# A change to a kernel

A Trainium2 kernel in Tile for eight cores. Each change is traced through the code before it is run; then its result is given, and at the end why.

## The inputs

From the reference program:

~~~python
D_MODEL = 1024
BATCH = 1
SEQ = 512
DEPTH = 1
MIX_WIDTH = D_MODEL
ATTN_WIDTH = D_MODEL // 2
HGRN_WIDTH = MIX_WIDTH - ATTN_WIDTH
DIFF_HEADS = 4
DIFF_VDIM = ATTN_WIDTH // DIFF_HEADS
DIFF_QK = DIFF_VDIM // 2
Q_BLOCK = 128
HGRN_HEADS = 4
HGRN_DIM = HGRN_WIDTH // HGRN_HEADS
HGRN_CHUNK = 64
PEER_HEADS = 8
N_KEYS = 128
N_EXPERTS = N_KEYS * N_KEYS
PEER_TOPK = 16
PEER_QDIM = 256
PEER_QHALF = PEER_QDIM // 2
PEER_TOKEN_BLOCK = 128
N_MOD = 6
EPS = 1e-6
SPLIT_SIZES = [DIFF_HEADS * 2 * DIFF_QK, DIFF_HEADS * 2 * DIFF_QK, ATTN_WIDTH,
               HGRN_WIDTH, HGRN_WIDTH, HGRN_WIDTH, HGRN_WIDTH]
IN_COLS = sum(SPLIT_SIZES)
SPLIT_POINTS = [int(v) for v in np.cumsum(SPLIT_SIZES)[:-1]]
kernel_name = "hybrid_diffattn_hgrn2_peer_block"
_drawn_inputs = setup_float32
def setup_float32(seed: int = 0) -> dict:
    key = jax.random.key(0)
    ks = jax.random.split(key, 20)
    f32 = jnp.float32
    D = D_MODEL
    nrm = lambda k, shp, s: jax.random.normal(k, shp, f32) * s
    gain = lambda k, shp: 1.0 + 0.02 * jax.random.normal(k, shp, f32)
    return {
        "x": nrm(ks[0], (BATCH, SEQ, D), 1.0),
        "c": nrm(ks[1], (BATCH, D), 1.0),
        "w_ada": nrm(ks[2], (DEPTH, D, N_MOD * D), 0.5 * D ** -0.5),
        "b_ada": nrm(ks[3], (DEPTH, N_MOD * D), 0.02),
        "g_pre_mix": gain(ks[4], (DEPTH, D)),
        "g_post_mix": gain(ks[5], (DEPTH, D)),
        "g_pre_ffn": gain(ks[6], (DEPTH, D)),
        "g_post_ffn": gain(ks[7], (DEPTH, D)),
        "w_in": nrm(ks[8], (DEPTH, D, IN_COLS), D ** -0.5),
        "lam_qk": nrm(ks[9], (DEPTH, 4, DIFF_QK), 0.1),
        "g_diff_sub": gain(ks[10], (DEPTH, DIFF_VDIM)),
        "lb_theta": nrm(ks[11], (DEPTH + 1, HGRN_WIDTH), 0.1),
        "g_hgrn_out": gain(ks[12], (DEPTH, HGRN_DIM)),
        "w_out": nrm(ks[13], (DEPTH, MIX_WIDTH, D), MIX_WIDTH ** -0.5),
        "w_pq": nrm(ks[14], (DEPTH, D, PEER_HEADS * PEER_QDIM), D ** -0.5),
        "sub_keys": nrm(ks[15], (DEPTH, PEER_HEADS, 2, N_KEYS, PEER_QHALF), PEER_QHALF ** -0.5),
        "expert_u": nrm(ks[16], (DEPTH, N_EXPERTS, D), D ** -0.5),
        "expert_v": nrm(ks[17], (DEPTH, N_EXPERTS, D), D ** -0.5),
    }
def setup_float32(seed=0):
    import zlib
    import numpy as np
    out = dict(_drawn_inputs(seed))
    spreads = {}
    factors = {'g_post_ffn': 8.0, 'lam_qk': 3.484, 'lb_theta': 4.566, 'g_hgrn_out': 3.08}
    for name, (base, spread) in spreads.items():
        noise = np.random.default_rng([zlib.crc32(name.encode()), seed]).standard_normal(out[name].shape)
        drawn = base * np.exp(spread * noise) if base else spread * noise
        out[name] = __import__('jax').numpy.asarray(drawn.astype(out[name].dtype))
    for name, factor in factors.items():
        out[name] = (out[name] * factor).astype(out[name].dtype)
    return out
def setup_inputs():
    return {k: jnp.asarray(v).astype(jnp.bfloat16) for k, v in setup_float32(0).items()}
~~~

## The kernel

This version passes the check below. Parts that the changes do not touch are left out, as marked.

~~~python
import contextlib
import ml_dtypes
import numpy as np
import concourse.bass as bass
import concourse.tile as tile
from concourse import mybir
from concourse.kernels.custom_comms.mesh import tile_mesh_einops_device
F32 = mybir.dt.float32
BF = mybir.dt.bfloat16
U32 = mybir.dt.uint32
U8 = mybir.dt.uint8
F16 = mybir.dt.float16
F32R = mybir.dt.float32r
ET = mybir.EngineType
ACTF = mybir.ActivationFunctionType
ALU = mybir.AluOpType
AX = mybir.AxisListType
GRP = [list(range(8))]
ALL = ("core_a", "core_b", "hbm")
LNEXP = "natural_log_exp_and_others"
EPS = 1e-6
def input_shard_spec():
    return {
        "c": (None, ALL),
        "w_ada": (None, ALL, None),
        "lb_theta": (None, ("core_b", "hbm")),
        "expert_u": (None, ALL, None),
        "expert_v": (None, ALL, None),
    }
def _consts():
    p = np.arange(128)
    ident = np.eye(128, dtype=np.float32)
    iota = np.broadcast_to(np.arange(128, dtype=np.float32), (128, 128))
    causal = np.where(p[None, :] > p[:, None], np.float32(-1e30), np.float32(0))
    blk = (p[:, None] // 8 == p[None, :] // 8).astype(np.float32)
    s, t = (p % 32)[:, None], np.arange(32)[None, :]
    diag = (s == t).astype(np.float32)
    masks = [((s // (2 * m) == t // (2 * m)) & ((s // m) % 2 == 0) & ((t // m) % 2 == 1)).astype(np.float32) for m in (1, 2, 4, 8, 16)]
    return np.concatenate([ident, iota, causal, blk, diag] + masks, axis=1).astype(ml_dtypes.bfloat16)
def kernel(tc, ins, outs):
    nc = tc.nc
    V, S, G, T = nc.vector, nc.scalar, nc.gpsimd, nc.tensor
    PS = bass.MemoryType.PSUM
    out = outs[0]
    def mm(o, l, r, start, stop, **kw):
        T.matmul(o, lhsT=l, rhs=r, start=start, stop=stop, **kw)
    def tt(eng, o, a, b, op):
        eng.tensor_tensor(out=o, in0=a, in1=b, op=op)
    def ts(eng, o, i, s1, op0, s2=None, op1=None):
        kw = {} if op1 is None else {"op1": op1}
        eng.tensor_scalar(out=o, in0=i, scalar1=s1, scalar2=s2, op0=op0, **kw)
    def act(o, i, f, **kw):
        S.activation(out=o, in_=i, func=f, **kw)
    def cp(eng, o, i):
        if eng is S:
            S.activation(out=o, in_=i, func=ACTF.Copy)
        else:
            eng.tensor_copy(out=o, in_=i)
    MUL, ADD, SUB = ALU.mult, ALU.add, ALU.subtract
    pid_sp = nc.sync.partition_id()
    pid = nc.partition_id()
    pid4 = pid // 4
    with contextlib.ExitStack() as es:
        cst = es.enter_context(tc.tile_pool(name="cst", bufs=1))
        psp = es.enter_context(tc.tile_pool(name="psp", bufs=1, space=PS))
        banks = [psp.tile([128, 512], F32, name=f"bk{i}") for i in range(8)]
        def bk(i):
            return banks[i][:]
        def bkb(i):
            return banks[i][:].bitcast(BF)
        es.enter_context(tc.manual_schedule(engines={ET.PE, ET.Activation, ET.DVE, ET.SP}))
        ctab = nc.inline_tensor(_consts(), name="ctab")
        cbf = cst.tile([128, 704], BF, name="cbf")
        identb = cbf[:, 0:128]
        iotab = cbf[:, 128:256]
        causb = cbf[:, 256:384]
        identf = cst.tile([128, 128], F32, name="identf")
        blkones = cst.tile([128, 128], F32, name="blkones")
        lmask = cst.tile([128, 5, 32], U8, name="lmask")
        onesr = cst.tile([128, 128], F32R, name="onesr")
        onesf = cst.tile([128, 128], F32, name="onesf")
        epsb = cst.tile([128, 1], F32, name="epsb")
        mhalf = cst.tile([128, 4], F32, name="mhalf")
        vecs = cst.tile([128, 84], F32, name="vecs")
        mod = cst.tile([128, 48], F32, name="mod")
        A1 = cst.tile([128, 8], F32, name="A1")
        G1 = cst.tile([128, 8], F32, name="G1")
        A2 = cst.tile([128, 8], F32, name="A2")
        G2 = cst.tile([128, 8], F32, name="G2")
        lam = cst.tile([128, 1], F32, name="lam")
        lbc = cst.tile([128, 5], F32, name="lbc")
        UT = cst.tile([128, 8, 2048], BF, name="UT")
        keyT = cst.tile([128, 16, 128], BF, name="keyT")
        xoT = cst.tile([128, 8, 64], F32, name="xoT")
        x1T = cst.tile([128, 8, 64], F32, name="x1T")
        qhl = cst.tile([128, 16, 2, 64], BF, name="qhl")
        h2hl = cst.tile([128, 2, 8, 64], BF, name="h2hl")
        h2all = cst.tile([128, 8, 8, 64], BF, name="h2all")
        x1t = cst.tile([128, 4, 128], F32, name="x1t")
        G2t = cst.tile([128, 128], F32, name="G2t")
        wout = cst.tile([128, 8, 1024], BF, name="wout")
        wpq = cst.tile([128, 8, 2048], BF, name="wpq")
        tm = cst.tile([128, 5, 128], F32, name="tm")
# ... lines 104 to 106 left out
        V.tensor_copy(out=onesr[:], in_=onesf[:])
        with contextlib.ExitStack() as ea:
            pa = ea.enter_context(tc.tile_pool(name="pa", bufs=1))
            wz = pa.tile([128, 128], BF, name="wz")
            G.memset(wz[:], 0.0)
            cc = pa.tile([128, 1], BF, name="cc")
            wada = pa.tile([128, 6144], BF, name="wada")
            xt = pa.tile([128, 4, 1024], BF, name="xt")
            rows = pa.tile([84, 128], BF, name="rows")
            lqb = pa.tile([128, 4, 64], BF, name="lqb")
            win = pa.tile([128, 8, 4, 128], BF, name="win")
            xo = pa.tile([64, 1024], BF, name="xo")
            keys = pa.tile([128, 16, 128], BF, name="keys")
            mp_a = pa.tile([128, 16], F32, name="mp_a")
            mp_b = pa.tile([128, 32], F32, name="mp_b")
            cs = pa.tile([128, 8, 64], F16, name="cs")
            cr = pa.tile([128, 8, 64], F16, name="cr")
# ... lines 124 to 127 left out
            for i in range(2):
                dma(out=wada[:, 1024 * i:1024 * i + 1024], in_=ins["w_ada"][0, :, 1024 * i:1024 * i + 1024])
            for i in range(4):
                (dma2 if i % 2 else dma)(out=xt[:, i, :], in_=ins["x"][0, i * 128:(i + 1) * 128, :])
            col0 = (pid_sp % 4) * 128 + (pid_sp // 4) * 1536
            def load_win(j):
                dma(out=win[:, :, j, :], in_=ins["w_in"][0, :, bass.ds(col0 + j * 512, 128)].rearrange("(k p) c -> p k c", p=128))
# ... lines 135 to 142 left out
            cf = pa.tile([128, 4], F32, name="cf")
            chl = pa.tile([128, 2], BF, name="chl")
# ... lines 145 to 151 left out
            def modcols(ps, lo, js):
                for j in js:
                    mm(ps[:, j, :], wada[:, (lo + j) * 128:(lo + j + 1) * 128], chl[:], True, True)
            def modsum(mr, lo, n):
                V.tensor_reduce(out=mod[:, lo:lo + n], in_=mr[:].rearrange("p r f -> p f r"), axis=AX.X, op=ADD)
                tt(V, mod[:, lo:lo + n], mod[:, lo:lo + n], vecs[:, lo:lo + n], ADD)
            def warm(n):
                for _ in range(n):
                    mm(bk(7)[:, 384:512], wz[:], wz[:], True, True)
# ... lines 161 to 165 left out
            mr_a = pa.tile([128, 8, 16], F32, name="mr_a")
            tile_mesh_einops_device(tc, mr_a[:], mp_a[:], repeat="R P F -> S P R F", replica_groups=GRP)
            uq = [pa.tile([128, 2, 1024], BF, name="uq", bufs=4) for _ in range(8)]
            def load_u(i):
                dma(out=uq[i][:], in_=ins["expert_u"][0, 256 * i:256 * i + 256, :].rearrange("(b p) d -> p b d", p=128))
# ... lines 171 to 177 left out
            for i in range(2):
                dma(out=wout[:, 4 * i:4 * i + 4, :], in_=ins["w_out"][0, 512 * i:512 * i + 512, :].rearrange("(k p) d -> p k d", p=128))
            def load_pq(i):
                dma(out=wpq[:, :, 512 * i:512 * i + 512], in_=ins["w_pq"][0, :, 512 * i:512 * i + 512].rearrange("(k p) d -> p k d", p=128))
            dma(out=keys[:], in_=ins["sub_keys"][0, :, :, :, :].rearrange("h j n d -> n (h j) d"))
            dma(out=xo[:], in_=ins["x"][0, bass.ds(pid_sp * 64, 64), :])
            load_pq(0)
            ssq = pa.tile([128, 4], F32, name="ssq")
            rst = pa.tile([128, 4], F32, name="rst")
            sqj = pa.tile([128, 1024], BF, name="sqj")
            dgh = pa.tile([128, 4, 128], BF, name="dgh")
            dgl = pa.tile([128, 4, 128], BF, name="dgl")
            sqv = pa.tile([128, 1024], BF, name="sqv")
# ... lines 191 to 197 left out
            for i in range(4):
                ts(V, dgh[:, i, :], identf[:], rst[:, i:i + 1], MUL)
            for i in range(4):
                V.scalar_tensor_tensor(out=dgl[:, i, :], in0=identf[:], scalar=rst[:, i:i + 1], in1=dgh[:, i, :], op0=MUL, op1=SUB)
# ... lines 202 to 204 left out
            XB = (0, 1, 2, 3, 6, 7, 0, 1)
            def xtr(k, i):
                o = bk(XB[k])[:, i * 128:(i + 1) * 128]
                mm(o, xt[:, i, k * 128:(k + 1) * 128], dgh[:, i, :], True, False)
                mm(o, xt[:, i, k * 128:(k + 1) * 128], dgl[:, i, :], False, True)
# ... lines 210 to 214 left out
            hh = pa.tile([128, 8, 512], F16, name="hh")
# ... lines 216 to 225 left out
            for k in range(8):
                mm(bk(7), win[:, k, 3, :], hh[:, k, :], k == 0, k == 7)
            for i in range(4):
                for k in range(8):
                    mm(bk(6)[:, i * 128:(i + 1) * 128], hh[:, k, i * 128:(i + 1) * 128], win[:, k, 2, :], k == 0, k == 7)
            lqp = pa.tile([128, 2, 64], F32, name="lqp")
            lqs = pa.tile([128, 2], F32, name="lqs")
# ... lines 233 to 250 left out
            gate = pa.tile([128, 512], F32, name="gate")
            vv = pa.tile([128, 4, 128], F32, name="vv")
            def utr(e, bank, eng):
                up = bkb(bank).rearrange("p (a b) -> p a b", b=128)
                for k in range(8):
                    T.transpose(up[:, k, :], uq[e // 2][:, e % 2, k * 128:(k + 1) * 128], identb)
                cp(eng, UT[:, :, e * 128:(e + 1) * 128], up)
            xf32 = xt[:].rearrange("p a b -> p (a b)").bitcast(F32)
            hf32 = hh[:].rearrange("p a b -> p (a b)").bitcast(F32)
            with tc.If(pid4 < 1) as cmp:
                with contextlib.ExitStack() as e3:
                    sa = e3.enter_context(tc.tile_pool(name="sa", bufs=2))
                    sb1 = e3.enter_context(tc.tile_pool(name="sb1", bufs=1))
                    kT = sb1.tile([128, 512], F32, name="kT")
                    qT = sb1.tile([128, 512], F32, name="qT")
                    V.tensor_copy(out=kT[:], in_=bk(5))
                    cp(S, qT[:], bk(4))
                    aT = sb1.tile([128, 4, 512], F32, name="aT")
                    eo = sb1.tile([128, 1024], F32, name="eo")
                    def scores(q):
                        nk = (q + 1) * 128
                        for j in range(2):
                            s = bk(2 * (q % 2) + j)
                            l = qT[64 * j:64 * j + 64, q * 128:nk]
                            if q:
                                mm(s[:, :nk - 128], l, kT[64 * j:64 * j + 64, :nk - 128], True, True)
                            mm(s[:, nk - 128:nk], l, kT[64 * j:64 * j + 64, nk - 128:nk], True, False)
                            mm(s[:, nk - 128:nk], identb, causb, False, True)
                    def soft_a(q):
                        nk = (q + 1) * 128
                        st = sa.tile([128, 8], F32, name="st")
                        e = (eo[:] if q % 2 else xf32[:, 0:1024]).rearrange("p (a b) -> p a b", a=2)
                        for j in range(2):
                            s = bk(2 * (q % 2) + j)
                            V.tensor_reduce(out=st[:, j:j + 1], in_=s[:, :nk], axis=AX.X, op=ALU.max)
                            ts(V, st[:, 2 + j:3 + j], st[:, j:j + 1], -0.125, MUL)
                            act(e[:, j, :nk], s[:, :nk], ACTF.Exp, scale=0.125, bias=st[:, 2 + j:3 + j], accum_out=st[:, 4 + j:5 + j])
                        return st, e
                    def soft_b(q, st, e):
                        nk = (q + 1) * 128
                        V.reciprocal(out=st[:, 6:8], in_=st[:, 4:6])
                        tt(V, st[:, 7:8], st[:, 7:8], lam[:], MUL)
                        ts(V, e[:, 0, :nk], e[:, 0, :nk], st[:, 6:7], MUL)
                        V.scalar_tensor_tensor(out=e[:, 1, :nk], in0=e[:, 1, :nk], scalar=st[:, 7:8], in1=e[:, 0, :nk], op0=MUL, op1=ADD)
                    def atrans(q, e):
                        tp = bk(4 + q % 2).rearrange("p (a b) -> p a b", b=128)
                        for k in range(q + 1):
                            T.transpose(tp[:, k, :], e[:, 1, k * 128:(k + 1) * 128], identf[:])
                        cp(S, aT[:, 0:q + 1, q * 128:(q + 1) * 128], tp[:, 0:q + 1, :])
                    scores(0)
                    scores(1)
                    cp(S, vv[:].rearrange("p a b -> p (a b)"), bk(6))
                    V.tensor_copy(out=gate[:], in_=onesf[:, 0:1].to_broadcast([128, 512]))
                    ts(V, gate[:], gate[:], vecs[:, 82:83], MUL, 0.8, MUL)
                    psB = bk(7)[:, 0:64].rearrange("p (a b) -> p a b", b=2)
                    modcols(psB, 16, range(0, 32))
                    se = [soft_a(0)]
                    V.tensor_reduce(out=mp_b[:], in_=psB, axis=AX.X, op=ADD)
                    for q in range(4):
                        if q < 3:
                            se.append(soft_a(q + 1))
                        soft_b(q, *se[q])
                        utr(2 * q, 6, V)
                        utr(2 * q + 1, 7, S)
                        atrans(q, se[q][1])
                        if q + 2 < 4:
                            scores(q + 2)
                    for i in range(4):
                        for k in range(i + 1):
                            mm(bk(0)[:, i * 128:(i + 1) * 128], vv[:, k, :], aT[:, k, i * 128:(i + 1) * 128], k == 0, k == i)
            with cmp.Else():
                with contextlib.ExitStack() as e3:
                    sb1 = e3.enter_context(tc.tile_pool(name="sh", bufs=1))
                    def ht(nm, n=512):
                        return sb1.tile([128, n], F32, name=nm)
                    th, fT, tq, tg, gg = (ht(n) for n in ("th", "fT", "tq", "tg", "gg"))
                    QA = [ht(f"QA{h}", 256) for h in range(2)]
                    KB = [ht(f"KB{h}", 256) for h in range(2)]
# ... lines 329 to 332 left out
                    H = [slice(0, 256), slice(256, 512)]
                    act(th[:], bk(5), ACTF.Tanh, scale=0.5)
# ... lines 335 to 352 left out
                    def upd(m, hf, last=False):
                        nb = 128 // m
                        qv = QA[hf][:].rearrange("p (n two m) -> p n two m", two=2, m=m)
                        kv = KB[hf][:].rearrange("p (n two m) -> p n two m", two=2, m=m)
                        tv = Ts[m][:].rearrange("p (h n two) -> p h n two", h=2, two=2)[:, hf]
                        tt(V, qv[:, :, 1, :], qv[:, :, 1, :], tv[:, :, 0:1].to_broadcast([128, nb, m]), MUL)
                        tt(V, kv[:, :, 0, :], kv[:, :, 0, :], tv[:, :, 1:2].to_broadcast([128, nb, m]), MUL)
                    def diagmm(bank, hf, rhs):
                        o = bk(bank)[:, 0:64].rearrange("p (i t) -> p i t", t=32)
                        for i in range(2):
                            for j in range(4):
                                sl = slice(i * 128 + 32 * j, i * 128 + 32 * j + 32)
                                mm(o[32 * j:32 * j + 32, i, :], KB[hf][:, sl], rhs[:, sl], True, True, tile_position=(0, 32 * j))
                        return o
                    psB = bk(5)[:, 64:128].rearrange("p (a b) -> p a b", b=2)
                    filler = [lambda e=e: utr(e, 6 + e % 2, S) for e in range(8)]
                    def fill(n=1):
                        for _ in range(n):
                            if filler:
                                filler.pop(0)()
                    def sdv(hf):
                        return Sd[hf][:].rearrange("p (a b) -> p a b", a=2)
# ... lines 375 to 377 left out
                    for lev in range(5):
# ... lines 379 to 387 left out
                        fill()
# ... lines 389 to 422 left out
                    fill(20)
                    for i in range(4):
                        for k in range(i + 1):
                            mm(bk(0)[:, i * 128:(i + 1) * 128], vv[:, k, :], So[:, k, i * 128:(i + 1) * 128], k == 0, k == i)
            S.preload_act_table_set(LNEXP)
            sq = pa.tile([128, 512], F32R, name="sq")
            rs = hf32[:, 0:512]
            go = hf32[:, 512:1024]
            for h in range(2):
                sl = slice(256 * h, 256 * h + 256)
                act(sq[:, sl], bk(0)[:, sl], ACTF.Square)
                tt(V, go[:, sl], gate[:, sl], bk(0)[:, sl], MUL)
                mm(bk(1 + h)[:, 0:256], onesr[:], sq[:, sl], True, True)
            for h in range(2):
                sl = slice(256 * h, 256 * h + 256)
                act(rs[:, sl], bk(1 + h)[:, 0:256], ACTF.Ln, scale=1.0 / 128, bias=epsb[:])
# ... lines 439 to 441 left out
            mr_b = pa.tile([128, 8, 32], F32, name="mr_b")
            tile_mesh_einops_device(tc, mr_b[:], mp_b[:], repeat="R P F -> S P R F", replica_groups=GRP, stream="b")
            V.tensor_copy(out=wpq[0:1, 0, 512:513], in_=cs[0:1, 0, 0:1])
            for i in range(4, 8):
                load_u(i)
            for i in range(1, 4):
                load_pq(i)
# ... lines 449 to 457 left out
            modsum(mr_b, 16, 32)
# ... lines 459 to 465 left out
            sq2 = pa.tile([128, 8, 64], F32R, name="sq2")
            r2 = pa.tile([128, 64], F32, name="r2")
            r3 = pa.tile([128, 64], F32, name="r3")
            t1 = hf32[:, 1024:1536].rearrange("p (a b) -> p a b", b=64)
            def bc8(a):
                return a.unsqueeze(2).to_broadcast([128, 8, 64])
            def colnorm(src, bank, r):
                mm(bk(bank), onesr[:], sq2[:].rearrange("p a b -> p (a b)"), True, True)
                V.tensor_reduce(out=r[:], in_=bk(bank).rearrange("p (a b) -> p b a", b=64), axis=AX.X, op=ADD)
                act(r[:], r[:], ACTF.Ln, scale=1.0 / 1024, bias=epsb[:])
                act(r[:], r[:], ACTF.Exp, scale=-0.5)
            act(sq2[:], yp, ACTF.Square)
            tt(V, t1, yp, bc8(G1[:]), MUL)
            colnorm(None, 1, r2)
            utr(8, 6, S)
            utr(9, 7, S)
            tt(V, t1, t1, r2[:].unsqueeze(1).to_broadcast([128, 8, 64]), MUL)
            tt(V, x1T[:], t1, xoT[:], ADD)
            act(sq2[:], x1T[:], ACTF.Square)
            tt(V, t1, x1T[:], bc8(A2[:]), MUL)
            colnorm(None, 2, r3)
            utr(10, 6, S)
            utr(11, 7, S)
            tt(V, t1, t1, r3[:].unsqueeze(1).to_broadcast([128, 8, 64]), MUL)
            sh2 = bc8(mod[:, 24:32])
            tt(V, h2hl[:, 0, :, :], t1, sh2, ADD)
            tile_mesh_einops_device(tc, h2all[:].rearrange("p r k t -> p r (k t)"), h2hl[:, 0, :, :].rearrange("p k t -> p (k t)"), repeat="R P F -> S P R F", replica_groups=GRP)
            tt(V, t1, t1, h2hl[:, 0, :, :], SUB)
            tt(V, h2hl[:, 1, :, :], t1, sh2, ADD)
# ... lines 495 to 505 left out
            for i in range(4):
                cp(S, tm[:, i, :].rearrange("p (t k) -> p t k", k=8), x1T[:, :, i * 16:(i + 1) * 16].rearrange("p k t -> p t k"))
            cp(S, tm[:, 4, :].rearrange("p (t k) -> p t k", k=8), G2[:].unsqueeze(1).to_broadcast([128, 16, 8]))
        with contextlib.ExitStack() as ep:
            pb = ep.enter_context(tc.tile_pool(name="pb", bufs=1))
            pw = ep.enter_context(tc.tile_pool(name="pw", bufs=2))
            VV = pb.tile([128, 16, 1024], BF, name="VV")
# ... lines 513 to 519 left out
            for c in range(2):
# ... lines 521 to 528 left out
                ss = pw.tile([128, 2, 2, 128], F32, name="ss")
                cp(S, ss[:], sp)
                Ss.append(ss)
            def dense_a(b):
                ap_ = bk((0, 1, 4)[b % 3])
                for k in range(8):
                    mm(ap_, UT[:, k, b * 128:(b + 1) * 128], h2all[:, :, k, :], k == 0, k == 7)
                act(Ag[:, b, :, :], ap_.rearrange("p (r t) -> p r t", t=64), ACTF.Gelu)
            def select_a(c):
                ss = Ss[c]
                v16 = pw.tile([128, 2, 2, 16], F32, name="v16")
                i16 = pw.tile([128, 2, 2, 16], U32, name="i16")
                s2 = pw.tile([128, 2, 2, 128], F32, name="s2", bufs=1)
# ... lines 542 to 550 left out
                cand = pw.tile([128, 2, 256], F32, name="cand", bufs=1)
                cand2 = pw.tile([128, 2, 256], F32, name="cand2", bufs=1)
                ts_ = pw.tile([128, 2, 16], F32, name="ts_")
                pos = pw.tile([128, 2, 16], U32, name="pos")
# ... lines 555 to 562 left out
                gt = pw.tile([128, 2, 16], F32, name="gt", bufs=1)
# ... lines 564 to 570 left out
                ib = pw.tile([128, 2, 2, 16], BF, name="ib")
                V.tensor_copy(out=ib[:], in_=i16[:])
                return gt, pos, ib
            def select_b(st):
                gt, pos, ib = st
                act(gt[:], gt[:], ACTF.Tanh, scale=0.5)
                qn = pw.tile([128, 3, 32], F32, name="qn")
                ab = pw.tile([128, 2, 32], U32, name="ab")
                abf = pw.tile([128, 2, 32], BF, name="abf")
# ... lines 580 to 583 left out
                eq = pw.tile([128, 2, 32, 16], BF, name="eq", bufs=1)
# ... lines 585 to 590 left out
                gu = pw.tile([128, 2, 16], F32, name="gu", bufs=1)
                gz = pw.tile([128, 2], F32, name="gz")
# ... lines 593 to 598 left out
                qt = pw.tile([128, 3, 32], F32, name="qt")
                V.transpose(out=qt[:].rearrange("p a b -> p (a b)"), in_=qn[:].rearrange("p a b -> p (a b)"))
                qp2 = pw.tile([128, 2, 32, 2], BF, name="qp2")
                V.tensor_copy(out=qp2[:], in_=qt[:, 0:2, :].unsqueeze(3).to_broadcast([128, 2, 32, 2]))
                gp2 = pw.tile([128, 32, 2], BF, name="gp2")
# ... lines 604 to 606 left out
            def onehots(qg, h):
                qp2, gp2 = qg
                oh = []
                for x in range(2):
                    o = pw.tile([128, 16, 128], BF, name=f"oh{x}")
                    ov = o[:].rearrange("p t (a b) -> p t a b", b=2)
                    tt(V, ov, iob, qp2[:, x, 16 * h:16 * h + 16, :].unsqueeze(2).to_broadcast([128, 16, 64, 2]), ALU.is_equal)
                    if x == 0:
                        tt(V, ov, ov, gp2[:, 16 * h:16 * h + 16, :].unsqueeze(2).to_broadcast([128, 16, 64, 2]), MUL)
                    oh.append(o)
                return oh
            def gates(oh, tix):
                Gs = wof[:, 2048 * (tix % 2):2048 * (tix % 2) + 2048].rearrange("p (i t) -> p i t", t=16)
                for t4 in range(4):
                    gp = bk(2 + t4 % 2).rearrange("p (t i) -> p t i", i=128)
                    for t in range(4):
                        mm(gp[:, t, :], oh[1][:, t4 * 4 + t, :], oh[0][:, t4 * 4 + t, :], True, True)
                    cp(S, Gs[:, :, t4 * 4:t4 * 4 + 4].rearrange("p i t -> p t i"), gp)
                Gr = wof[:, 4096 + 2048 * (tix % 2):4096 + 2048 * (tix % 2) + 2048].rearrange("p (r i t) -> p r i t", i=16, t=16)
                tile_mesh_einops_device(tc, Gr.rearrange("p r i t -> p r (i t)"), Gs.rearrange("p (s i) t -> p s (i t)", s=8), rearrange="R P S F -> S P R F", replica_groups=GRP, stream="g")
                return Gr
            def weights(Gr, tix, eng):
                Wc = wpf[:, 8192 + 2048 * tix:8192 + 2048 * tix + 2048].rearrange("p (b r t) -> p b r t", r=8, t=16)
                for q in range(4):
                    sl = slice(4 * q, 4 * q + 4)
                    tt(eng, Wc[:, sl, :, :], Gr[:, :, sl, :].rearrange("p r b t -> p b r t"), Ag[:, sl, :, 16 * tix:16 * tix + 16], MUL)
                return Wc
            def outmm(Wc, pr, d):
                for b in range(16):
                    mm(bk(2 * pr + d), Wc[:, b, :, :], VV[:, b, 512 * d:512 * d + 512], b == 0, b == 15)
            def outsend(pr):
                ys = pw.tile([128, 8, 128], BF, name="ys")
                cp(S, ys[:, 0:4, :].rearrange("p a b -> p (a b)"), bk(2 * pr))
                V.tensor_copy(out=ys[:, 4:8, :].rearrange("p a b -> p (a b)"), in_=bk(2 * pr + 1))
                yr = pw.tile([128, 8, 128], BF, name="yr")
                tile_mesh_einops_device(tc, yr[:], ys[:], rearrange="R (S a) b c -> S (a b) R c", replica_groups=GRP)
                return yr
            def final(yr, tix):
# ... lines 645 to 647 left out
                st2 = pw.tile([128, 2], F32, name="st2")
                jk = pw.tile([128, 128], F32, name="jk")
# ... lines 650 to 654 left out
                fo = pw.tile([128, 128], F32, name="fo")
                V.scalar_tensor_tensor(out=fo[:], in0=yp2, scalar=st2[:, 1:2], in1=G2t[:], op0=MUL, op1=MUL)
                fb = pw.tile([128, 128], BF, name="fb")
                tt(V, fb[:], fo[:], x1t[:, tix, :], ADD)
                fr = pw.tile([128, 8, 128], BF, name="fr")
# ... lines 660 to 708 left out
~~~

## The check

Each version is built for the chip and then run in the instruction-level simulator with its race detector on. The run must end, and the outputs must be finite and agree with the reference within bounds. A version can fail by a data race, a semaphore race, a deadlock, NaN or inf, wrong values, a read of memory that it has not written, or a refusal by the build. The simulator fills memory that was never written with NaN and refuses most reads of bytes that still belong to an earlier tile. Tile gives a tile its slot at its first write; tiles of one tag take their slots in the order in which the code first writes them, while other ready work may be reordered; a deadlock over slots is found when the kernel is built.

## Change 1, to the kernel above

~~~diff
--- before.py
+++ after.py
@@ -92,7 +92,7 @@
         UT = cst.tile([128, 8, 2048], BF, name="UT")
         keyT = cst.tile([128, 16, 128], BF, name="keyT")
         xoT = cst.tile([128, 8, 64], F32, name="xoT")
-        x1T = cst.tile([128, 8, 64], F32, name="x1T")
+        x1T = [cst.tile([128, 8, 32], F32, name=f"x1T{h}") for h in range(2)]
         qhl = cst.tile([128, 16, 2, 64], BF, name="qhl")
         h2hl = cst.tile([128, 2, 8, 64], BF, name="h2hl")
         h2all = cst.tile([128, 8, 8, 64], BF, name="h2all")
@@ -125,10 +125,10 @@
             dma(out=cc[:], in_=ins["c"][:, :].rearrange("o p -> p o"))
             dma2(out=cbf[:, 0:256], in_=ctab[:, 0:256])
             S.preload_act_table_set("exp_and_others")
+            for i in range(4):
+                (dma2 if i % 2 else dma)(out=xt[:, i, :], in_=ins["x"][0, i * 128:(i + 1) * 128, :])
             for i in range(2):
                 dma(out=wada[:, 1024 * i:1024 * i + 1024], in_=ins["w_ada"][0, :, 1024 * i:1024 * i + 1024])
-            for i in range(4):
-                (dma2 if i % 2 else dma)(out=xt[:, i, :], in_=ins["x"][0, i * 128:(i + 1) * 128, :])
             col0 = (pid_sp % 4) * 128 + (pid_sp // 4) * 1536
             def load_win(j):
                 dma(out=win[:, :, j, :], in_=ins["w_in"][0, :, bass.ds(col0 + j * 512, 128)].rearrange("(k p) c -> p k c", p=128))
@@ -182,6 +182,8 @@
             dma(out=keys[:], in_=ins["sub_keys"][0, :, :, :, :].rearrange("h j n d -> n (h j) d"))
             dma(out=xo[:], in_=ins["x"][0, bass.ds(pid_sp * 64, 64), :])
             load_pq(0)
+            load_u(4)
+            load_u(5)
             ssq = pa.tile([128, 4], F32, name="ssq")
             rst = pa.tile([128, 4], F32, name="rst")
             sqj = pa.tile([128, 1024], BF, name="sqj")
@@ -195,10 +197,11 @@
                     act(sqj[:], xt[:, i, :], ACTF.Square, accum_out=ssq[:, i:i + 1])
             act(rst[:], ssq[:], ACTF.Ln, scale=1.0 / 1024, bias=epsb[:])
             act(rst[:], rst[:], ACTF.Exp, scale=-0.5)
-            for i in range(4):
-                ts(V, dgh[:, i, :], identf[:], rst[:, i:i + 1], MUL)
-            for i in range(4):
-                V.scalar_tensor_tensor(out=dgl[:, i, :], in0=identf[:], scalar=rst[:, i:i + 1], in1=dgh[:, i, :], op0=MUL, op1=SUB)
+            for i0 in (0, 2):
+                for i in (i0, i0 + 1):
+                    ts(V, dgh[:, i, :], identf[:], rst[:, i:i + 1], MUL)
+                for i in (i0, i0 + 1):
+                    V.scalar_tensor_tensor(out=dgl[:, i, :], in0=identf[:], scalar=rst[:, i:i + 1], in1=dgh[:, i, :], op0=MUL, op1=SUB)
             vps = bkb(5)[:, 0:84]
             T.transpose(vps, rows[:], identb[:84, :84])
             V.tensor_copy(out=vecs[:], in_=vps)
@@ -223,11 +226,13 @@
                 if k < 2:
                     for i in range(4):
                         xtr(k + 6, i)
-            for k in range(8):
-                mm(bk(7), win[:, k, 3, :], hh[:, k, :], k == 0, k == 7)
-            for i in range(4):
+            def proj_g():
                 for k in range(8):
-                    mm(bk(6)[:, i * 128:(i + 1) * 128], hh[:, k, i * 128:(i + 1) * 128], win[:, k, 2, :], k == 0, k == 7)
+                    mm(bk(7), win[:, k, 3, :], hh[:, k, :], k == 0, k == 7)
+            def proj_v():
+                for i in range(4):
+                    for k in range(8):
+                        mm(bk(6)[:, i * 128:(i + 1) * 128], hh[:, k, i * 128:(i + 1) * 128], win[:, k, 2, :], k == 0, k == 7)
             lqp = pa.tile([128, 2, 64], F32, name="lqp")
             lqs = pa.tile([128, 2], F32, name="lqs")
             tt(V, lbc[:, 0:1], vecs[:, 80:81], vecs[:, 81:82], SUB)
@@ -257,68 +262,7 @@
                 cp(eng, UT[:, :, e * 128:(e + 1) * 128], up)
             xf32 = xt[:].rearrange("p a b -> p (a b)").bitcast(F32)
             hf32 = hh[:].rearrange("p a b -> p (a b)").bitcast(F32)
-            with tc.If(pid4 < 1) as cmp:
-                with contextlib.ExitStack() as e3:
-                    sa = e3.enter_context(tc.tile_pool(name="sa", bufs=2))
-                    sb1 = e3.enter_context(tc.tile_pool(name="sb1", bufs=1))
-                    kT = sb1.tile([128, 512], F32, name="kT")
-                    qT = sb1.tile([128, 512], F32, name="qT")
-                    V.tensor_copy(out=kT[:], in_=bk(5))
-                    cp(S, qT[:], bk(4))
-                    aT = sb1.tile([128, 4, 512], F32, name="aT")
-                    eo = sb1.tile([128, 1024], F32, name="eo")
-                    def scores(q):
-                        nk = (q + 1) * 128
-                        for j in range(2):
-                            s = bk(2 * (q % 2) + j)
-                            l = qT[64 * j:64 * j + 64, q * 128:nk]
-                            if q:
-                                mm(s[:, :nk - 128], l, kT[64 * j:64 * j + 64, :nk - 128], True, True)
-                            mm(s[:, nk - 128:nk], l, kT[64 * j:64 * j + 64, nk - 128:nk], True, False)
-                            mm(s[:, nk - 128:nk], identb, causb, False, True)
-                    def soft_a(q):
-                        nk = (q + 1) * 128
-                        st = sa.tile([128, 8], F32, name="st")
-                        e = (eo[:] if q % 2 else xf32[:, 0:1024]).rearrange("p (a b) -> p a b", a=2)
-                        for j in range(2):
-                            s = bk(2 * (q % 2) + j)
-                            V.tensor_reduce(out=st[:, j:j + 1], in_=s[:, :nk], axis=AX.X, op=ALU.max)
-                            ts(V, st[:, 2 + j:3 + j], st[:, j:j + 1], -0.125, MUL)
-                            act(e[:, j, :nk], s[:, :nk], ACTF.Exp, scale=0.125, bias=st[:, 2 + j:3 + j], accum_out=st[:, 4 + j:5 + j])
-                        return st, e
-                    def soft_b(q, st, e):
-                        nk = (q + 1) * 128
-                        V.reciprocal(out=st[:, 6:8], in_=st[:, 4:6])
-                        tt(V, st[:, 7:8], st[:, 7:8], lam[:], MUL)
-                        ts(V, e[:, 0, :nk], e[:, 0, :nk], st[:, 6:7], MUL)
-                        V.scalar_tensor_tensor(out=e[:, 1, :nk], in0=e[:, 1, :nk], scalar=st[:, 7:8], in1=e[:, 0, :nk], op0=MUL, op1=ADD)
-                    def atrans(q, e):
-                        tp = bk(4 + q % 2).rearrange("p (a b) -> p a b", b=128)
-                        for k in range(q + 1):
-                            T.transpose(tp[:, k, :], e[:, 1, k * 128:(k + 1) * 128], identf[:])
-                        cp(S, aT[:, 0:q + 1, q * 128:(q + 1) * 128], tp[:, 0:q + 1, :])
-                    scores(0)
-                    scores(1)
-                    cp(S, vv[:].rearrange("p a b -> p (a b)"), bk(6))
-                    V.tensor_copy(out=gate[:], in_=onesf[:, 0:1].to_broadcast([128, 512]))
-                    ts(V, gate[:], gate[:], vecs[:, 82:83], MUL, 0.8, MUL)
-                    psB = bk(7)[:, 0:64].rearrange("p (a b) -> p a b", b=2)
-                    modcols(psB, 16, range(0, 32))
-                    se = [soft_a(0)]
-                    V.tensor_reduce(out=mp_b[:], in_=psB, axis=AX.X, op=ADD)
-                    for q in range(4):
-                        if q < 3:
-                            se.append(soft_a(q + 1))
-                        soft_b(q, *se[q])
-                        utr(2 * q, 6, V)
-                        utr(2 * q + 1, 7, S)
-                        atrans(q, se[q][1])
-                        if q + 2 < 4:
-                            scores(q + 2)
-                    for i in range(4):
-                        for k in range(i + 1):
-                            mm(bk(0)[:, i * 128:(i + 1) * 128], vv[:, k, :], aT[:, k, i * 128:(i + 1) * 128], k == 0, k == i)
-            with cmp.Else():
+            with tc.If(pid4 > 0) as cmp:
                 with contextlib.ExitStack() as e3:
                     sb1 = e3.enter_context(tc.tile_pool(name="sh", bufs=1))
                     def ht(nm, n=512):
@@ -331,6 +275,8 @@
                     So = xf32.rearrange("p (a b) -> p a b", a=4)
                     G.memset(So, 0.0)
                     H = [slice(0, 256), slice(256, 512)]
+                    proj_g()
+                    proj_v()
                     act(th[:], bk(5), ACTF.Tanh, scale=0.5)
                     act(tq[:], bk(4), ACTF.Tanh, scale=0.5)
                     ts(V, fT[:], th[:], lbc[:, 1:2], MUL, lbc[:, 2:3], ADD)
@@ -365,7 +311,7 @@
                                 mm(o[32 * j:32 * j + 32, i, :], KB[hf][:, sl], rhs[:, sl], True, True, tile_position=(0, 32 * j))
                         return o
                     psB = bk(5)[:, 64:128].rearrange("p (a b) -> p a b", b=2)
-                    filler = [lambda e=e: utr(e, 6 + e % 2, S) for e in range(8)]
+                    filler = [lambda e=e: utr(e, 6 + e % 2, S) for e in range(4)]
                     def fill(n=1):
                         for _ in range(n):
                             if filler:
@@ -385,7 +331,8 @@
                             modcols(psB, 16, range(16 * lev - 16, 16 * lev))
                         if lev == 3:
                             V.tensor_reduce(out=mp_b[:], in_=psB, axis=AX.X, op=ADD)
-                        fill()
+                        if lev != 1:
+                            fill()
                     for hf in range(2):
                         o4 = bk(2 * hf).rearrange("p (i t) -> p i t", t=128)
                         for i in range(2):
@@ -420,32 +367,107 @@
                         cp(S if i else V, So[:, i, 256:512], bk(4 + i)[:, 128:384])
                     V.scalar_tensor_tensor(out=gate[:], in0=tg[:], scalar=1.0, in1=gg[:], op0=ADD, op1=MUL)
                     ts(V, gate[:], gate[:], vecs[:, 83:84], MUL, 0.5, MUL)
-                    fill(20)
                     for i in range(4):
                         for k in range(i + 1):
-                            mm(bk(0)[:, i * 128:(i + 1) * 128], vv[:, k, :], So[:, k, i * 128:(i + 1) * 128], k == 0, k == i)
+                            mm(bk(1 + i // 2)[:, (i % 2) * 128:(i % 2) * 128 + 128], vv[:, k, :], So[:, k, i * 128:(i + 1) * 128], k == 0, k == i)
+            with cmp.Else():
+                with contextlib.ExitStack() as e3:
+                    sa = e3.enter_context(tc.tile_pool(name="sa", bufs=2))
+                    sb1 = e3.enter_context(tc.tile_pool(name="sb1", bufs=1))
+                    kT = sb1.tile([128, 512], F32, name="kT")
+                    qT = sb1.tile([128, 512], F32, name="qT")
+                    V.tensor_copy(out=kT[:], in_=bk(5))
+                    cp(S, qT[:], bk(4))
+                    aT = sb1.tile([128, 4, 512], F32, name="aT")
+                    eo = sb1.tile([128, 1024], F32, name="eo")
+                    def scores(q):
+                        nk = (q + 1) * 128
+                        for j in range(2):
+                            s = bk(2 * (q % 3) + j)
+                            l = qT[64 * j:64 * j + 64, q * 128:nk]
+                            if q:
+                                mm(s[:, :nk - 128], l, kT[64 * j:64 * j + 64, :nk - 128], True, True)
+                            mm(s[:, nk - 128:nk], l, kT[64 * j:64 * j + 64, nk - 128:nk], True, False)
+                            mm(s[:, nk - 128:nk], identb, causb, False, True)
+                    def soft_a(q):
+                        nk = (q + 1) * 128
+                        st = sa.tile([128, 8], F32, name="st")
+                        e = (eo[:] if q % 2 else xf32[:, 0:1024]).rearrange("p (a b) -> p a b", a=2)
+                        for j in range(2):
+                            s = bk(2 * (q % 3) + j)
+                            V.tensor_reduce(out=st[:, j:j + 1], in_=s[:, :nk], axis=AX.X, op=ALU.max)
+                            ts(V, st[:, 2 + j:3 + j], st[:, j:j + 1], -0.125, MUL)
+                            act(e[:, j, :nk], s[:, :nk], ACTF.Exp, scale=0.125, bias=st[:, 2 + j:3 + j], accum_out=st[:, 4 + j:5 + j])
+                        return st, e
+                    def soft_b(q, st, e):
+                        nk = (q + 1) * 128
+                        V.reciprocal(out=st[:, 6:8], in_=st[:, 4:6])
+                        tt(V, st[:, 7:8], st[:, 7:8], lam[:], MUL)
+                        ts(V, e[:, 0, :nk], e[:, 0, :nk], st[:, 6:7], MUL)
+                        V.scalar_tensor_tensor(out=e[:, 1, :nk], in0=e[:, 1, :nk], scalar=st[:, 7:8], in1=e[:, 0, :nk], op0=MUL, op1=ADD)
+                    def atrans(q, e):
+                        tp = bk(6).rearrange("p (a b) -> p a b", b=128)
+                        for k in range(q + 1):
+                            T.transpose(tp[:, k, :], e[:, 1, k * 128:(k + 1) * 128], identf[:])
+                        cp(S, aT[:, 0:q + 1, q * 128:(q + 1) * 128], tp[:, 0:q + 1, :])
+                    def ut(e, eng):
+                        utr(e, 7, eng)
+                    scores(0)
+                    scores(1)
+                    proj_v()
+                    scores(2)
+                    se = [soft_a(0)]
+                    cp(S, vv[:].rearrange("p a b -> p (a b)"), bk(6))
+                    se.append(soft_a(1))
+                    soft_b(0, *se[0])
+                    psB = bk(7)[:, 0:64].rearrange("p (a b) -> p a b", b=2)
+                    modcols(psB, 16, range(0, 16))
+                    atrans(0, se[0][1])
+                    scores(3)
+                    se.append(soft_a(2))
+                    soft_b(1, *se[1])
+                    modcols(psB, 16, range(16, 32))
+                    atrans(1, se[1][1])
+                    V.tensor_reduce(out=mp_b[:], in_=psB, axis=AX.X, op=ADD)
+                    se.append(soft_a(3))
+                    soft_b(2, *se[2])
+                    ut(0, S)
+                    atrans(2, se[2][1])
+                    ut(1, V)
+                    soft_b(3, *se[3])
+                    ut(2, S)
+                    V.tensor_copy(out=gate[:], in_=onesf[:, 0:1].to_broadcast([128, 512]))
+                    ts(V, gate[:], gate[:], vecs[:, 82:83], MUL, 0.8, MUL)
+                    atrans(3, se[3][1])
+                    ut(3, V)
+                    po = (bk(1), bk(2))
+                    for i in range(4):
+                        for k in range(i + 1):
+                            mm(po[i // 2][:, (i % 2) * 128:(i % 2) * 128 + 128], vv[:, k, :], aT[:, k, i * 128:(i + 1) * 128], k == 0, k == i)
+            pn = ea.enter_context(tc.tile_pool(name="pn", bufs=1))
             S.preload_act_table_set(LNEXP)
-            sq = pa.tile([128, 512], F32R, name="sq")
+            sq = pn.tile([128, 512], F32R, name="sq")
             rs = hf32[:, 0:512]
             go = hf32[:, 512:1024]
             for h in range(2):
                 sl = slice(256 * h, 256 * h + 256)
-                act(sq[:, sl], bk(0)[:, sl], ACTF.Square)
-                tt(V, go[:, sl], gate[:, sl], bk(0)[:, sl], MUL)
-                mm(bk(1 + h)[:, 0:256], onesr[:], sq[:, sl], True, True)
+                act(sq[:, sl], bk(1 + h)[:, 0:256], ACTF.Square)
+                tt(V, go[:, sl], gate[:, sl], bk(1 + h)[:, 0:256], MUL)
+                mm(bk(3 + h)[:, 0:256], onesr[:], sq[:, sl], True, True)
             for h in range(2):
                 sl = slice(256 * h, 256 * h + 256)
-                act(rs[:, sl], bk(1 + h)[:, 0:256], ACTF.Ln, scale=1.0 / 128, bias=epsb[:])
+                act(rs[:, sl], bk(3 + h)[:, 0:256], ACTF.Ln, scale=1.0 / 128, bias=epsb[:])
                 act(rs[:, sl], rs[:, sl], ACTF.Exp, scale=-0.5)
                 tt(V, cs[:].rearrange("p r t -> p (r t)")[:, sl], go[:, sl], rs[:, sl], MUL)
             tile_mesh_einops_device(tc, cr[:], cs[:], rearrange="R P S F -> S P R F", replica_groups=GRP)
-            mr_b = pa.tile([128, 8, 32], F32, name="mr_b")
+            mr_b = pn.tile([128, 8, 32], F32, name="mr_b")
             tile_mesh_einops_device(tc, mr_b[:], mp_b[:], repeat="R P F -> S P R F", replica_groups=GRP, stream="b")
             V.tensor_copy(out=wpq[0:1, 0, 512:513], in_=cs[0:1, 0, 0:1])
-            for i in range(4, 8):
-                load_u(i)
-            for i in range(1, 4):
-                load_pq(i)
+            load_pq(1)
+            load_u(6)
+            load_u(7)
+            load_pq(2)
+            load_pq(3)
             xop = bkb(7)[:, 0:512].rearrange("p (a b) -> p a b", b=64)
             for k in range(8):
                 T.transpose(xop[:, k, :], xo[:, k * 128:(k + 1) * 128], identb[:64, :64])
@@ -455,6 +477,8 @@
                 for j in range(8):
                     T.transpose(kp[:, j, :], keys[:, 8 * i + j, :], identb)
                 cp(S if i else V, keyT[:, 8 * i:8 * i + 8, :], kp)
+            for e in range(4, 8):
+                utr(e, (5, 6)[e % 2], S if e % 2 else V)
             modsum(mr_b, 16, 32)
             tt(V, G1[:], mod[:, 16:24], vecs[:, 56:64], MUL)
             V.scalar_tensor_tensor(out=A2[:], in0=mod[:, 32:40], scalar=1.0, in1=vecs[:, 64:72], op0=ADD, op1=MUL)
@@ -463,35 +487,45 @@
             for d in range(8):
                 for k in range(8):
                     mm(yp[:, d, :], wout[:, k, d * 128:(d + 1) * 128], cr[:, k, :], k == 0, k == 7)
-            sq2 = pa.tile([128, 8, 64], F32R, name="sq2")
-            r2 = pa.tile([128, 64], F32, name="r2")
-            r3 = pa.tile([128, 64], F32, name="r3")
-            t1 = hf32[:, 1024:1536].rearrange("p (a b) -> p a b", b=64)
-            def bc8(a):
-                return a.unsqueeze(2).to_broadcast([128, 8, 64])
-            def colnorm(src, bank, r):
-                mm(bk(bank), onesr[:], sq2[:].rearrange("p a b -> p (a b)"), True, True)
-                V.tensor_reduce(out=r[:], in_=bk(bank).rearrange("p (a b) -> p b a", b=64), axis=AX.X, op=ADD)
-                act(r[:], r[:], ACTF.Ln, scale=1.0 / 1024, bias=epsb[:])
-                act(r[:], r[:], ACTF.Exp, scale=-0.5)
-            act(sq2[:], yp, ACTF.Square)
-            tt(V, t1, yp, bc8(G1[:]), MUL)
-            colnorm(None, 1, r2)
+            sh2 = mod[:, 24:32]
+            def bch(a):
+                return a.unsqueeze(2).to_broadcast([128, 8, 32])
+            def bcr(a):
+                return a[:].unsqueeze(1).to_broadcast([128, 8, 32])
+            sqh = [pn.tile([128, 8, 32], F32R, name=f"sqh{h}") for h in range(2)]
+            rh = [pn.tile([128, 32], F32, name=f"rh{h}") for h in range(2)]
+            th_ = [pn.tile([128, 8, 32], F32, name=f"th{h}") for h in range(2)]
+            t2h = [pn.tile([128, 8, 32], F32, name=f"t2h{h}") for h in range(2)]
+            T32 = [slice(0, 32), slice(32, 64)]
+            def rsum(bank0):
+                for h in range(2):
+                    mm(bk(bank0 + h)[:, 0:256], onesr[:], sqh[h][:].rearrange("p a b -> p (a b)"), True, True)
+                for h in range(2):
+                    V.tensor_reduce(out=rh[h][:], in_=bk(bank0 + h)[:, 0:256].rearrange("p (a b) -> p b a", b=32), axis=AX.X, op=ADD)
+                    act(rh[h][:], rh[h][:], ACTF.Ln, scale=1.0 / 1024, bias=epsb[:])
+                    act(rh[h][:], rh[h][:], ACTF.Exp, scale=-0.5)
+            for h in range(2):
+                act(sqh[h][:], yp[:, :, T32[h]], ACTF.Square)
+            for h in range(2):
+                tt(V, th_[h][:], yp[:, :, T32[h]], bch(G1[:]), MUL)
+            rsum(1)
             utr(8, 6, S)
+            for h in range(2):
+                tt(V, th_[h][:], th_[h][:], bcr(rh[h]), MUL)
+                tt(V, x1T[h][:], th_[h][:], xoT[:, :, T32[h]], ADD)
+                act(sqh[h][:], x1T[h][:], ACTF.Square)
+                tt(G, t2h[h][:], x1T[h][:], bch(A2[:]), MUL)
             utr(9, 7, S)
-            tt(V, t1, t1, r2[:].unsqueeze(1).to_broadcast([128, 8, 64]), MUL)
-            tt(V, x1T[:], t1, xoT[:], ADD)
-            act(sq2[:], x1T[:], ACTF.Square)
-            tt(V, t1, x1T[:], bc8(A2[:]), MUL)
-            colnorm(None, 2, r3)
-            utr(10, 6, S)
-            utr(11, 7, S)
-            tt(V, t1, t1, r3[:].unsqueeze(1).to_broadcast([128, 8, 64]), MUL)
-            sh2 = bc8(mod[:, 24:32])
-            tt(V, h2hl[:, 0, :, :], t1, sh2, ADD)
+            rsum(3)
+            utr(10, 5, S)
+            for h in range(2):
+                tt(V, t2h[h][:], t2h[h][:], bcr(rh[h]), MUL)
+                tt(V, h2hl[:, 0, :, T32[h]], t2h[h][:], bch(sh2), ADD)
             tile_mesh_einops_device(tc, h2all[:].rearrange("p r k t -> p r (k t)"), h2hl[:, 0, :, :].rearrange("p k t -> p (k t)"), repeat="R P F -> S P R F", replica_groups=GRP)
-            tt(V, t1, t1, h2hl[:, 0, :, :], SUB)
-            tt(V, h2hl[:, 1, :, :], t1, sh2, ADD)
+            utr(11, 6, S)
+            for h in range(2):
+                tt(V, t2h[h][:], t2h[h][:], h2hl[:, 0, :, T32[h]], SUB)
+                tt(V, h2hl[:, 1, :, T32[h]], t2h[h][:], bch(sh2), ADD)
             for c4 in range(4):
                 qp = bk(c4 % 2)[:, 0:256].rearrange("p (a b) -> p a b", b=64)
                 for j in range(4):
@@ -504,7 +538,7 @@
                 tt(V, qhl[:, c4 * 4:c4 * 4 + 4, 1, :], qp, qhl[:, c4 * 4:c4 * 4 + 4, 0, :], SUB)
                 utr(12 + c4, 6 + c4 % 2, S if c4 % 2 else V)
             for i in range(4):
-                cp(S, tm[:, i, :].rearrange("p (t k) -> p t k", k=8), x1T[:, :, i * 16:(i + 1) * 16].rearrange("p k t -> p t k"))
+                cp(S, tm[:, i, :].rearrange("p (t k) -> p t k", k=8), x1T[i // 2][:, :, (i % 2) * 16:(i % 2) * 16 + 16].rearrange("p k t -> p t k"))
             cp(S, tm[:, 4, :].rearrange("p (t k) -> p t k", k=8), G2[:].unsqueeze(1).to_broadcast([128, 16, 8]))
         with contextlib.ExitStack() as ep:
             pb = ep.enter_context(tc.tile_pool(name="pb", bufs=1))
~~~

### Trace

1. The hunks, in order.
- `x1T` becomes two [128, 8, 32] F32 tiles in `cst`, with the same total bytes.
- The `xt` loads move ahead of the two `wada` loads.
- `load_u(4)` and `load_u(5)` are added after `load_pq(0)`, which touches tag `uq`.
- The `dgh`/`dgl` loops are paired.
- The bank 7 and bank 6 projections become `proj_g` and `proj_v`.
- The `If` arms swap under `pid4 > 0`. The HGRN arm now transposes e = 0..3 and writes its result to banks 1 and 2. The attention arm uses `q % 3` banks, bank 6 for `atrans`, and e = 0..3 in bank 7.
- Pool `pn` is added. The norm sums move to banks 3 and 4. The order of `load_pq`/`load_u` after the arms changes.
- `utr(4..7)` move after the arms, into banks 6 and 5.
- The post-mix norm and the pre-FFN norm are split into halves, the pre-FFN one with a GpSimd multiply.
- `tm` is copied from the two `x1T` halves.

2. `x1T`. The index `x1T[i // 2][:, :, (i % 2) * 16:(i % 2) * 16 + 16]` gives i=0 half 0 columns 0..15, i=1 half 0 columns 16..31, and i=3 half 1 columns 16..31. These are tokens 0..15, 16..31 and 48..63, as in the old slice. Each half is written by `tt(V, x1T[h][:], th_[h][:], xoT[:, :, T32[h]], ADD)` before it is read. Closed.

3. The `xt`/`wada` swap changes only issue order, and both destinations are distinct tiles. The paired `dgh`/`dgl` loop writes `dgh[:, i]` before the `dgl` line reads it, for i = 0,1 and then 2,3. Closed.

4. Tag `uq`. The allocation line is `uq = [pa.tile([128, 2, 1024], BF, name="uq", bufs=4) for _ in range(8)]`: eight tiles, four slots, and the diff leaves `bufs=4` alone. A tile takes its slot at its first write, which is `dma(out=uq[i][:], ...)` in `load_u(i)`. The question is how many `uq` tiles are first written before the `If`, and how many of those are released there.

5. Readers. `utr(e, ...)` reads `uq[e // 2]`, so e = 0,1 read `uq[0]`, e = 2,3 read `uq[1]`, e = 4,5 read `uq[2]`, and e = 6,7 read `uq[3]`. `utr` is defined just above `xf32`, `hf32` and the `If`, with no call between. Its first calls are `ut(0, S)` in the attention arm and `fill()` in the HGRN arm. Hence no transpose of `uq[0]` stands before the `If` in either version.

6. Writers before the `If`. In the passing code the visible loads cover i = 4..7, after the arms. Its attention arm is printed whole, contains no `load_u`, and transposes e = 0..7. So `uq[0]..uq[3]` must be written before the `If`; the exact lines are left out. Those four fill the four slots. The change adds `load_u(4)` and `load_u(5)` before the `If`, giving six first writes over four slots.

7. If the omitted loads of, say, `uq[2]` and `uq[3]` came after the new lines, slots would go to 0, 1, 4, 5, and the later two would be the ones without a slot. The count is still six. The order of the omitted lines does not alter the shortage.

8. Can a slot be released in time? A release depends on all accessors of the old tile. For `uq[0]` these include `utr(0)` and `utr(1)`, inside the arms. The block from `tc.If(pid4 > 0)` is scheduled as one unit, and instructions inside cannot be interleaved with those outside. `load_u(4)` stands outside and before it, and SP is under `manual_schedule`, which keeps its written order. So `load_u(4)` must be placed before the block, its slot comes free only after readers within the block, and the block cannot be scheduled before the code ahead of it. That is a cycle over slots.

9. Could the load simply stall on its queue while PE runs on into the arm? That would need the load placed without a slot, or scheduled across the `If` boundary. The first contradicts slot allocation at the first write, and the second contradicts the discrete unit. In the passing code `for i in range(4, 8): load_u(i)` stood after both arms, when `utr(0..7)` had released all four slots. The change removes that ordering, so the suspicion stands.

10. After the arms, `load_u(6)` and `load_u(7)` need the slots of `uq[2]` and `uq[3]`, whose readers `utr(4..7)` now come later in the text. They are in the same straight-line region and PE can reach them while SP waits, so this is a second pressure point but not by itself a certain cycle. `load_pq(2)` and `load_pq(3)` queue behind it.

11. Attention arm banks. `scores(0)` uses banks 0,1, `scores(1)` 2,3, and `scores(2)` 4,5 after `kT` and `qT` have been copied out. `scores(3)` returns to 0,1 after `soft_a(0)` read them. `proj_v` fills bank 6, `vv` copies it, and then `atrans(0)` overwrites it. `modcols` uses bank 7, which is reduced to `mp_b` before `ut(0, S)`. The output goes to banks 1 and 2 after `soft_a(3)` and `soft_a(1)` read theirs. Each accumulation group finishes before the next starts in its bank, so a bit clear does no harm: the Trainium skill's PSUM page says `first_mm` clears bits and not data. Closed.

12. HGRN arm. `fill()` runs at lev 0, 2, 3, 4, four calls for four fillers, so `utr(0..3)` all run without `fill(20)`. `proj_g` and `proj_v` precede the arm's reads. Some reads of banks 6 and 7 are left out.

13. Norm halves. `act(sqh[h][:], ...)` writes F32R as `sq2` did. `tt(G, t2h[h][:], x1T[h][:], bch(A2[:]), MUL)` has SBUF operands only, legal since the Trainium skill's PSUM page bars GpSimd just from PSUM. `rsum(1)` uses banks 1,2 and `rsum(3)` banks 3,4, each written before its reduce. `sh2` is now the raw slice, and `bch(sh2)` broadcasts it to [128, 8, 32]. Closed.

14. Weighing. The arithmetic rewrites close on their own lines. The early `load_u(4)` asks a fifth slot of a four-slot tag whose first release needs readers inside the following `If`, on every core and every schedule. It is met first, when the kernel is built. The forecast is a deadlock over the `uq` slots.

Verdict before the run: it deadlocks (chance of passing: 8 in 100).

### Result

The version deadlocked.

~~~text
concourse.bass_interp.DeadlockException: Deadlock detected!
Tile uq_266 (needed by I-285, InstDMACopy from kernel.py::170) is waiting for a slot of tag 'uq' (without tag= or offset=, a tile's tag is its name) of pool 'pa' (bufs=4); all of that tag's slots are held by uq_262, uq_263, uq_264, uq_265.
If the tiles on a line above must be live at the same time, raise bufs= for their tag or give some of them another tag.
Core 0, ins I-286, InstDMACopy from kernel.py::170 deadlocked waiting for instruction I-285, InstDMACopy from kernel.py::170 to start in instruction I-286
Core 0, ins I-432, InstRegisterAlu from kernel.py::265 deadlocked waiting for instruction I-286, InstDMACopy from kernel.py::170 to start in instruction I-432
Core 0, ins I-422, BassTileConditionalBlock from kernel.py::265 deadlocked waiting for instruction I-432, InstRegisterAlu from kernel.py::265 to start in instruction I-422
Core 0, ins I-994, BassTilePoolBoundary (alloc boundary of pool pn) from kernel.py::447 deadlocked waiting for instruction I-992, BassTilePoolBoundary (release boundary of pool sb1) from kernel.py::374 to complete in instruction I-994
Core 0, ins I-994, BassTilePoolBoundary (alloc boundary of pool pn) from kernel.py::447 deadlocked waiting for instruction I-993, BassTilePoolBoundary (release boundary of pool sa) from kernel.py::374 to complete in instruction I-994
Core 0, ins I-994, BassTilePoolBoundary (alloc boundary of pool pn) from kernel.py::447 deadlocked waiting for instruction I-785, BassTilePoolBoundary (release boundary of pool sh) from kernel.py::266 to complete in instruction I-994
Core 0, ins I-997, InstLoadActFuncSet from kernel.py::448 deadlocked waiting for instruction I-422, BassTileConditionalBlock from kernel.py::265 to start in instruction I-997
Core 0, ins I-999, InstActivation from kernel.py::53 deadlocked waiting for instruction I-661, InstMatmult from kernel.py::46 to complete in instruction I-999
[cut]
~~~

## Trying a fix

Step 8 found it: uq_266 is uq[4], and I-285 is its load, stopped because uq_262 to uq_265 hold all four slots. I-286, load_u(5), then the conditional I-422 wait behind it. Six slots keep both early loads; tag sharing pays for them. The message is cut.

~~~diff
--- before.py
+++ after.py
@@ -166,5 +166,5 @@
             mr_a = pa.tile([128, 8, 16], F32, name="mr_a")
             tile_mesh_einops_device(tc, mr_a[:], mp_a[:], repeat="R P F -> S P R F", replica_groups=GRP)
-            uq = [pa.tile([128, 2, 1024], BF, name="uq", bufs=4) for _ in range(8)]
+            uq = [pa.tile([128, 2, 1024], BF, name="uq", bufs=6) for _ in range(8)]
             def load_u(i):
                 dma(out=uq[i][:], in_=ins["expert_u"][0, 256 * i:256 * i + 256, :].rearrange("(b p) d -> p b d", p=128))
@@ -187,6 +187,6 @@
             ssq = pa.tile([128, 4], F32, name="ssq")
             rst = pa.tile([128, 4], F32, name="rst")
-            sqj = pa.tile([128, 1024], BF, name="sqj")
-            dgh = pa.tile([128, 4, 128], BF, name="dgh")
+            sqj = pa.tile([128, 1024], BF, name="sqj", tag="hh")
+            dgh = pa.tile([128, 4, 128], BF, name="dgh", tag="sqv")
             dgl = pa.tile([128, 4, 128], BF, name="dgl")
             sqv = pa.tile([128, 1024], BF, name="sqv")
~~~

Six loads find six slots; load_u(6) and load_u(7) reuse uq[0] and uq[1], released after the arms. Per partition, uq adds 8192 bytes, pn removes 5632 from pa, and sharing saves 2048 with hh and 1024 with sqv, so the arms lose nothing. The risk is an unprinted late use of sqj or sqv, which are likely scratch for ssq only, or a second fault hidden by the first. Chance of passing: 77 in 100.

The patched version passed the check.

The run confirms that six `uq` slots and both tag sharings build and pass; the patched version was not run on a chip. It cures the fault and keeps both early loads. It gives up SBUF: two slots more, 8192 bytes per partition. The sharings give back 3072 of them, at the price that `hh` waits for `sqj` and `dgh` for `sqv`. That `sqj` and `sqv` are scratch for `ssq` only was a guess at left-out lines. No run tested the sharings alone, so their need is unproven.

## Why change 1 failed

The rule that decides is that a tile takes its slot at its first write, and that Tile schedules an `If` as one unit, so a reader inside the block cannot free a slot for a write that SP's kept order puts before the block. The message shows the slots held and the block waiting behind the loads; that the first releases wait for readers inside the block comes from the code. Before the change, `for i in range(4, 8):` stood after both arms, which had transposed e = 0..7, and so protected these loads.

On a chip. The build stops while the instructions are being ordered, so no program exists and nothing reaches a chip.

The trace in hindsight. The forecast was right. Steps 4 to 8 decided it, and they hold. Step 6 inferred the loads of `uq[0]` to `uq[3]` from left-out lines, and the message bears it out.

Step 10's pressure point came from four slots. With six, `load_u(6)` and `load_u(7)` take the slots of `uq[0]` and `uq[1]`, released by the arms, and need not wait for `utr(4..7)`; the patched version removes it. Step 12 left some reads of banks 6 and 7 open for unprinted lines; the pass settles them for the simulator.

To carry over. When a load is hoisted ahead of a conditional block, count the tiles of its tag first written before the block against `bufs`, and find where the last reader of each slot's old tile stands; a reader inside the block cannot free a slot for a load that the block waits on. Where the load is to stay early, give the tag more slots and recount the space.
